# A change to a kernel

A Trainium2 kernel in Tile for eight cores. Each change is traced through the code before it is run; then its result is given, and at the end why.

## The reference

~~~python
import math
import jax, jax.numpy as jnp
from jax import lax
import numpy as np
D_MODEL = 1024
BATCH = 1
SEQ = 2048
DEPTH = 1
D_CONV = D_MODEL
CONV_K = 3
D_SSM = D_MODEL
SSM_HEAD_DIM = 64
SSM_HEADS = D_SSM // SSM_HEAD_DIM
SSM_GROUPS = 2
HEADS_PER_GROUP = SSM_HEADS // SSM_GROUPS
D_STATE = 128
SSM_CONV_K = 4
CHUNK = 128
SSM_CONV_DIM = D_SSM + 2 * SSM_GROUPS * D_STATE
D_MIX = D_CONV + D_SSM
IN_COLS = 3 * D_CONV + D_SSM + SSM_CONV_DIM + SSM_HEADS
D_FF = 4 * D_MODEL
EPS = 1e-6
kernel_name = "hybrid_shortconv_ssd_parallel_groups"
def _rmsnorm(x, g):
    xf = x.astype(jnp.float32)
    y = xf * lax.rsqrt(jnp.mean(xf * xf, axis=-1, keepdims=True) + EPS)
    return (y * g.astype(jnp.float32)).astype(x.dtype)
def _causal_depthwise_conv(u, w):
    k, ch = w.shape
    return lax.conv_general_dilated(
        u, w[:, None, :].astype(u.dtype), window_strides=(1,), padding=[(k - 1, 0)],
        dimension_numbers=("NWC", "WIO", "NWC"), feature_group_count=ch)
def _ssd_chunked(x, dt, a, b, c):
    bsz, t = x.shape[:2]
    nc = t // CHUNK
    g, e, p, n = SSM_GROUPS, HEADS_PER_GROUP, SSM_HEAD_DIM, D_STATE
    xdt = (x * dt[..., None]).reshape(bsz, nc, CHUNK, g, e, p)
    adt = (dt * a).reshape(bsz, nc, CHUNK, g, e).transpose(0, 1, 3, 4, 2)
    bc = b.reshape(bsz, nc, CHUNK, g, n)
    cc = c.reshape(bsz, nc, CHUNK, g, n)
    cs = jnp.cumsum(adt, axis=-1)
    mask = jnp.tril(jnp.ones((CHUNK, CHUNK), dtype=bool))
    seg = jnp.where(mask, cs[..., :, None] - cs[..., None, :], -jnp.inf)
    decay_ls = jnp.exp(seg)
    scores = jnp.einsum("bclgn,bcsgn->bcgls", cc, bc)
    m = scores[:, :, :, None] * decay_ls
    y_diag = jnp.einsum("bcgels,bcsgep->bclgep", m, xdt)
    decay_to_end = jnp.exp(cs[..., -1:] - cs)
    states = jnp.einsum("bclgn,bcgel,bclgep->bcgepn", bc, decay_to_end, xdt)
    chunk_decay = jnp.exp(cs[..., -1])
    def step(carry, inp):
        s_c, d_c = inp
        return carry * d_c[..., None, None] + s_c, carry
    init = jnp.zeros((bsz, g, e, p, n), jnp.float32)
    _, prev = lax.scan(step, init, (jnp.moveaxis(states, 1, 0), jnp.moveaxis(chunk_decay, 1, 0)))
    prev = jnp.moveaxis(prev, 0, 1)
    y_off = jnp.einsum("bclgn,bcgepn,bcgel->bclgep", cc, prev, jnp.exp(cs))
    return (y_diag + y_off).reshape(bsz, t, SSM_HEADS, p)
def setup_float32(seed: int = 0) -> dict:
    key = jax.random.key(0)
    ks = jax.random.split(key, 20)
    f32 = jnp.float32
    nrm = lambda k, s, scale: jax.random.normal(k, s, f32) * scale
    gain = lambda k, s: 1.0 + 0.02 * jax.random.normal(k, s, f32)
    x = jax.random.normal(ks[0], (BATCH, SEQ, D_MODEL), f32)
    dt_min, dt_max = 1e-3, 1e-1
    u = jax.random.uniform(ks[6], (DEPTH, SSM_HEADS), f32)
    dt0 = jnp.exp(u * (math.log(dt_max) - math.log(dt_min)) + math.log(dt_min))
    dt_bias = dt0 + jnp.log(-jnp.expm1(-dt0))
    a_log = jnp.log(jax.random.uniform(ks[7], (DEPTH, SSM_HEADS), f32, 1.0, 16.0))
    return {
        "x": x,
        "norm_mix_pre": gain(ks[1], (DEPTH, D_MODEL)),
        "w_in": nrm(ks[2], (DEPTH, D_MODEL, IN_COLS), D_MODEL ** -0.5),
        "conv_a_w": nrm(ks[3], (DEPTH, CONV_K, D_CONV), CONV_K ** -0.5),
        "ssm_conv_w": nrm(ks[4], (DEPTH, SSM_CONV_K, SSM_CONV_DIM), SSM_CONV_K ** -0.5),
        "ssm_conv_b": nrm(ks[5], (DEPTH, SSM_CONV_DIM), 0.02),
        "dt_bias": dt_bias,
        "a_log": a_log,
        "d_skip": gain(ks[8], (DEPTH, SSM_HEADS)),
        "conv_out_norm": gain(ks[9], (DEPTH, D_CONV)),
        "ssm_out_norm": gain(ks[10], (DEPTH, D_SSM)),
        "w_out": nrm(ks[11], (DEPTH, D_MIX, D_MODEL), D_MIX ** -0.5),
        "norm_mix_post": gain(ks[12], (DEPTH, D_MODEL)),
        "norm_mlp_pre": gain(ks[13], (DEPTH, D_MODEL)),
        "w_up": nrm(ks[14], (DEPTH, D_MODEL, D_FF), D_MODEL ** -0.5),
        "w_down": nrm(ks[15], (DEPTH, D_FF, D_MODEL), D_FF ** -0.5),
        "norm_mlp_post": gain(ks[16], (DEPTH, D_MODEL)),
    }
def reference_float32(x, norm_mix_pre, w_in, conv_a_w, ssm_conv_w, ssm_conv_b, dt_bias, a_log, d_skip,
              conv_out_norm, ssm_out_norm, w_out, norm_mix_post, norm_mlp_pre, w_up, w_down,
              norm_mlp_post):
    bsz, t, _ = x.shape
    split_at = [D_CONV, 2 * D_CONV, 3 * D_CONV, 3 * D_CONV + D_SSM,
                3 * D_CONV + D_SSM + SSM_CONV_DIM]
    for i in range(DEPTH):
        h = _rmsnorm(x, norm_mix_pre[i])
        proj = jnp.einsum("btd,de->bte", h, w_in[i])
        x_a, c_a, b_a, z, xbc, dt_raw = jnp.split(proj, split_at, axis=-1)
        y_a = b_a * _causal_depthwise_conv(c_a * x_a, conv_a_w[i])
        y_a = _rmsnorm(y_a, conv_out_norm[i])
        xbc = _causal_depthwise_conv(xbc, ssm_conv_w[i]) + ssm_conv_b[i].astype(xbc.dtype)
        xbc = jax.nn.silu(xbc)
        xs, bs, cs_ = jnp.split(xbc, [D_SSM, D_SSM + SSM_GROUPS * D_STATE], axis=-1)
        xs = xs.reshape(bsz, t, SSM_HEADS, SSM_HEAD_DIM).astype(jnp.float32)
        bs = bs.reshape(bsz, t, SSM_GROUPS, D_STATE).astype(jnp.float32)
        cs_ = cs_.reshape(bsz, t, SSM_GROUPS, D_STATE).astype(jnp.float32)
        dt = jax.nn.softplus(dt_raw.astype(jnp.float32) + dt_bias[i].astype(jnp.float32))
        a = -jnp.exp(a_log[i].astype(jnp.float32))
        y_s = _ssd_chunked(xs, dt, a, bs, cs_) + d_skip[i].astype(jnp.float32)[:, None] * xs
        y_s = y_s.reshape(bsz, t, D_SSM) * jax.nn.silu(z.astype(jnp.float32))
        y_s = _rmsnorm(y_s.reshape(bsz, t, SSM_GROUPS, D_SSM // SSM_GROUPS),
                       ssm_out_norm[i].reshape(SSM_GROUPS, D_SSM // SSM_GROUPS))
        y_s = y_s.reshape(bsz, t, D_SSM).astype(x.dtype)
        mix = jnp.einsum("bte,ed->btd", jnp.concatenate([y_a, y_s], axis=-1), w_out[i])
        x = x + _rmsnorm(mix, norm_mix_post[i])
        h = _rmsnorm(x, norm_mlp_pre[i])
        f = jnp.square(jax.nn.relu(jnp.einsum("btd,df->btf", h, w_up[i])))
        f = jnp.einsum("btf,fd->btd", f, w_down[i])
        x = x + _rmsnorm(f, norm_mlp_post[i])
    return x
_first_inputs = setup_float32
def setup_float32(seed=0):
    import zlib
    import numpy as np
    out = dict(_first_inputs(seed))
    spreads = {}
    factors = {'ssm_conv_b': 3.595,
     'd_skip': 8.0,
     'conv_out_norm': 5.491,
     'ssm_out_norm': 5.501,
     'norm_mix_post': 3.878,
     'norm_mlp_pre': 4.113,
     'norm_mlp_post': 4.954}
    for name, (base, spread) in spreads.items():
        noise = np.random.default_rng([zlib.crc32(name.encode()), seed]).standard_normal(out[name].shape)
        drawn = base * np.exp(spread * noise) if base else spread * noise
        out[name] = __import__('jax').numpy.asarray(drawn.astype(out[name].dtype))
    for name, factor in factors.items():
        out[name] = (out[name] * factor).astype(out[name].dtype)
    return out
_narrow_inputs = setup_float32
def setup_float32(seed=0):
    out = dict(_narrow_inputs(seed))
    wider = {'d_skip': 5.22,
     'conv_out_norm': 4.34,
     'ssm_out_norm': 4.44,
     'norm_mix_post': 3.07,
     'norm_mlp_pre': 3.43,
     'norm_mlp_post': 4.14}
    for name, times in wider.items():
        mean = out[name].mean()
        out[name] = (mean + times * (out[name] - mean)).astype(out[name].dtype)
    return out
_drawn_inputs = setup_float32
def setup_float32(seed=0):
    import zlib
    import numpy as np
    out = dict(_drawn_inputs(seed))
    spreads = {}
    factors = {}
    for name, (base, spread) in spreads.items():
        noise = np.random.default_rng([zlib.crc32(name.encode()), seed]).standard_normal(out[name].shape)
        drawn = base * np.exp(spread * noise) if base else spread * noise
        out[name] = __import__('jax').numpy.asarray(drawn.astype(out[name].dtype))
    for name, factor in factors.items():
        out[name] = (out[name] * factor).astype(out[name].dtype)
    return out
def setup_inputs():
    return {k: jnp.asarray(v).astype(jnp.bfloat16) for k, v in setup_float32(0).items()}
def reference(**inputs):
    out = reference_float32(**{k: v.astype(jnp.float32) for k, v in inputs.items()})
    return jax.tree.map(lambda v: v.astype(jnp.bfloat16), out)
~~~

## The kernel

This version passes the check below.

~~~python
import ml_dtypes
import numpy as np
import concourse.bass as bass
from concourse import mybir
BF = mybir.dt.bfloat16
F32 = mybir.dt.float32
AF = mybir.ActivationFunctionType
ALU = mybir.AluOpType
G8 = [list(range(8))]
EPS = 1e-6
PE = mybir.EngineType.PE
def input_shard_spec():
    return {"x": (None, ("core_a", "core_b", "hbm"), None)}
def kernel(tc, ins, outs):
    nc = tc.nc
    V, S, P, T = nc.vector, nc.scalar, nc.gpsimd, nc.tensor
    pi = np.arange(128)
    blk_d = nc.inline_tensor(np.concatenate([(pi[:, None] % n == pi[None, :] % n) for n in (64, 32)], axis=1).astype(ml_dtypes.bfloat16), name="blk_tab")
    sel_d = nc.inline_tensor(np.eye(8, k=-1).astype(ml_dtypes.bfloat16), name="prev_tab")
    import contextlib
    es = contextlib.ExitStack()
    with es:
        cp = es.enter_context(tc.sbuf_pool(name="cp", bufs=1))
        wp = es.enter_context(tc.sbuf_pool(name="wp", bufs=13))
        e4p = es.enter_context(tc.sbuf_pool(name="e4p", bufs=11))
        e2p = es.enter_context(tc.sbuf_pool(name="e2p", bufs=7))
        sp = es.enter_context(tc.sbuf_pool(name="sp", bufs=3))
        pp = es.enter_context(tc.psum_pool(name="pp", bufs=8))
        es.enter_context(tc.manual_schedule(engines={PE}))
        def psf(shape, dt=F32):
            return pp.tile(shape, dt, name="ps", tag="ps")
        def e4(shape, dt, name):
            return e4p.tile(shape, dt, name=name, tag="e4")
        def e2(shape, dt, name):
            return e2p.tile(shape, dt, name=name, tag="e2")
        warm = e2([128, 512], BF, "warm")
        V.memset(warm[:], 0.0)
        S.preload_act_table_set("natural_log_exp_and_others")
        wps = psf([128, 512])
        def warmup(n):
            for _ in range(n):
                T.matmul(wps[:], lhsT=warm[:, 0:128], rhs=warm[:], start=True, stop=True)
        warmup(5)
        cst = cp.tile([128, 4, 128], BF, name="cst")
        ident, triu, strl, ones = (cst[:, i, :] for i in range(4))
        V.memset(ones, 1.0)
        def mask(out, op, sign):
            return P.affine_select(out=out, in_=ones, compare_op=op, fill=0.0, base=0, pattern=[[-sign, 128]], channel_multiplier=sign)
        mask(ident, ALU.is_equal, 1)
        NS = mybir.DependencyInfo(mybir.DependencyClass.NoSync, mybir.DependencyReason.DATA)
        SY = mybir.DependencyInfo(mybir.DependencyClass.Sync, mybir.DependencyReason.DATA)
        def after(later, earlier, why):
            tc.add_manual_dep(later.ins, earlier.ins.name, NS, reason=why)
        dg = e2([128, 2, 128], BF, "dg")
        sc2 = e2([128, 448], BF, "sc2")
        gm = sc2[:, 0:192].rearrange("p (r c) -> p r c", c=24)
        rrb = sc2[:, 192:448].rearrange("p (c t) -> p c t", c=2)
        a2o = e2([128, 8, 66], F32, "a2o")
        pr = e2([128, 8, 128], BF, "pr")
        a2i = e2([128, 8, 66], F32, "a2i")
        pf = e2([128, 8, 128], BF, "pf")
        prv = pr[:].rearrange("p a b -> p (a b)")
        gath = cp.tile([128, 8, 24], BF, name="gath")
        col = contextlib.ExitStack()
        cc1 = col.enter_context(tc.collective(replica_groups=G8, shared_outs=[gath[:], a2o[:], pr[:]], sems=3))
        xt = cp.tile([128, 2, 1024], BF, name="xt")
        x2d = ins["x"][0]
        prow = cp.tile([108, 128], BF, name="prow")
        for c in range(2):
            nc.sync.dma_start(out=xt[:, c, :], in_=x2d[c * 128:(c + 1) * 128, :])
            if c == 0:
                nc.sync.dma_start(out=prow[0:8, :], in_=ins["norm_mix_pre"][0].rearrange("(t c) -> t c", c=128))
        w_in = ins["w_in"][0].rearrange("(k p) e -> p k e", p=128)
        wz0 = wp.tile([128, 8, 512], BF, name="wz0", tag="w")
        rows, r0 = [], 8
        for nm in ("ssm_conv_w", "ssm_conv_b", "conv_a_w", "conv_out_norm", "norm_mlp_pre"):
            src = ins[nm][0]
            src = src.rearrange("k (t c) -> (k t) c", c=128) if len(src.shape) == 2 else src.rearrange("(t c) -> t c", c=128)
            n = src.shape[0]
            rows.append((prow[r0:r0 + n, :], src))
            r0 += n
        msk = cp.tile([128, 8, 1], BF, name="msk")
        sv = cp.tile([128, 3, 16], BF, name="sv")
        smalls = [(sv[:, i, :], ins[nm][0].partition_broadcast(128)) for i, nm in enumerate(("dt_bias", "a_log"))]
        smalls.append((msk[:, :, 0], sel_d[bass.ds(P.partition_id(), 1), :].partition_broadcast(128)))
        smalls += rows + [(sv[:, 2, :], ins["d_skip"][0].partition_broadcast(128))]
        last = None
        for o, i in smalls:
            d = P.dma_start(out=o, in_=i)
            if last is not None:
                after(d, last, "order of need")
            last = d
        GMP, CW, CB, AW, CON, GML = 0, 8, 56, 68, 92, 100
        gmix = cp.tile([128, 1024], BF, name="gmix")
        gson = cp.tile([128, 1024], BF, name="gson")
        wbc = wp.tile([128, 8, 512], BF, name="wbc", tag="w")
        wdt = cp.tile([128, 8, 16], BF, name="wdt")
        for k in range(0, 4, 2):
            nc.sync.dma_start(out=wz0[:, k:k + 2, :], in_=w_in[:, k:k + 2, 3072:3584])
        nc.sync.dma_start(out=wdt[:], in_=w_in[:, :, 5632:5648])
        for k in range(4, 8, 2):
            nc.sync.dma_start(out=wz0[:, k:k + 2, :], in_=w_in[:, k:k + 2, 3072:3584])
        for k in range(0, 4, 2):
            nc.sync.dma_start(out=wbc[:, k:k + 2, :], in_=w_in[:, k:k + 2, 5120:5632])
        after(mask(triu, ALU.is_ge, -1), last, "loads first")
        after(mask(strl, ALU.is_gt, 1), last, "loads first")
        def wchunk(src, behind=None):
            t = wp.tile([128, 4096], BF, name="w", tag="w")
            v = t[:].rearrange("p (a b) -> p a b", a=src.shape[1])
            d = nc.sync.dma_start(out=v, in_=src)
            if behind is not None:
                tc.add_manual_dep(d.ins, behind.ins.name, SY, reason="queue behind the exchange")
            return v
        def win(c0):
            return wchunk(w_in[:, :, c0:c0 + 512], tabs["send0"])
        w_out = ins["w_out"][0].rearrange("(k p) e -> p k e", p=128)
        w_up = ins["w_up"][0].rearrange("(k p) e -> p k e", p=128)
        w_dn = ins["w_down"][0].rearrange("(k p) e -> p k e", p=128)
        eps = cp.tile([128, 1], F32, name="eps")
        V.memset(eps[:], EPS)
        tabs = {}
        silus = []
        def rsq(out, ss, n, rows=128):
            if "reload" in tabs:
                tabs["rsq"] = S.activation(out, ss, AF.Abs_reciprocal_sqrt, bias=eps[:rows, :], scale=1.0 / n)
                after(tabs["rsq"], tabs["reload"], "table order")
                return tabs["rsq"]
            l = sp.tile(list(out.shape), F32, name="rsl", tag="rsl%d" % out.shape[-1], bufs=3 if out.shape[-1] == 1 else 1)
            ln = S.activation(l[:rows], ss, AF.Ln, bias=eps[:rows, :], scale=1.0 / n)
            tabs["rsq"] = S.activation(out, l[:rows], AF.Exp, scale=-0.5)
            return ln
        junk = cp.tile([128, 1024], BF, name="junk")
        ss1 = cp.tile([128, 2], F32, name="ss1")
        rs1 = cp.tile([128, 2], F32, name="rs1")
        evd, evb = [], []
        hR = e4([128, 8, 256], BF, "hR")
        pc = cp.tile([128, 108], F32, name="pc")
        pt0 = psf([128, 8], BF)
        def par(j):
            return pc[:, j:j + 1]
        for c in range(2):
            for hf in range(2):
                tp = psf([128, 4, 128], BF)
                for k in range(4):
                    kk = hf * 4 + k
                    T.transpose(tp[:, k, :], xt[:, c, kk * 128:(kk + 1) * 128], ident)
                if c == 0 and hf == 0:
                    T.transpose(pt0[:], prow[0:8, :], ident[:8, :8])
                    V.tensor_copy(pc[:, 0:8], pt0[:])
                if c and hf:
                    for k in range(4):
                        e = S.activation(hR[:, 4 + k, 128:256], tp[:, k, :], AF.Copy, scale=par(GMP + 4 + k))
                        evb.append(e)
                    continue
                evd.append(V.tensor_tensor(hR[:, hf * 4:hf * 4 + 4, c * 128:(c + 1) * 128], tp[:],
                                           pc[:, GMP + hf * 4:GMP + hf * 4 + 4].unsqueeze(2).broadcast_to([128, 4, 128]), ALU.mult))
        for c in range(2):
            S.activation(junk[:], xt[:, c, :], AF.Square, accum_out=ss1[:, c:c + 1])
            rsq(rs1[:, c:c + 1], ss1[:, c:c + 1], 1024)
            d = V.tensor_scalar_mul(dg[:, c, :], ident, rs1[:, c:c + 1])
            after(d, evd[2], "tokens first")
        for e in evb:
            after(e, tabs["rsq"], "tokens first")
        zs = e4([128, 2, 1024], BF, "zs")
        zp = [psf([128, 512]) for _ in range(2)]
        def zraw(c, k, k1):
            for kk in range(k, k1):
                T.matmul(zp[c][:], lhsT=hR[:, kk, c * 128:(c + 1) * 128], rhs=wz0[:, kk, :], start=(kk == 0), stop=(kk == 7))
        zraw(0, 0, 3)
        hT = cp.tile([128, 8, 260], BF, name="hT")
        rrow = psf([128, 2, 128])
        def normed():
            for c in range(2):
                T.matmul(rrow[:, c, :], lhsT=ones, rhs=dg[:, c, :], start=True, stop=True)
            S.copy(rrb, rrow[:])
            for c in range(2):
                n = V.tensor_tensor(hT[:, :, 3 + c * 128:131 + c * 128], hR[:, :, c * 128:(c + 1) * 128],
                                    rrb[:, c:c + 1, :].broadcast_to([128, 8, 128]), ALU.mult)
                if c == 0:
                    after(n, hl, "halo first")
                tabs["hT"] = n
        zraw(1, 0, 3)
        ph = psf([128, 1, 3])
        T.matmul(ph[:, 0, :], lhsT=ones, rhs=dg[:, 1, 125:128], start=True, stop=True)
        hal = cp.tile([128, 8, 3], BF, name="hal")
        hl = V.tensor_tensor(hal[:], hR[:, :, 253:256], ph[:].broadcast_to([128, 8, 3]), ALU.mult)
        inc = cc1.remote_dma_broadcast_einops(gath[:], hal[:].rearrange("p a b -> p (a b)"), remote_sem=cc1.sems[0], repeat="R p f -> S p R f")
        for k in range(4, 8, 2):
            d = nc.sync.dma_start(out=wbc[:, k:k + 2, :], in_=w_in[:, k:k + 2, 5120:5632])
            tc.add_manual_dep(d.ins, hl.ins.name, SY, reason="queue behind the exchange")
        tabs["send0"] = hl
        cc1.wait_inc(cc1.sems[0], inc, acquire=[gath[:]])
        normed()
        zraw(0, 3, 5)
        av = cp.tile([128, 16], F32, name="av")
        ae = S.activation(av[:], sv[:, 1, :], AF.Exp)
        after(ae, tabs["rsq"], "tokens first")
        V.tensor_scalar_mul(av[:], av[:], -1.0)
        pd = psf([128, 2, 16])
        for c in range(2):
            for k in range(8):
                T.matmul(pd[:, c, :], lhsT=hR[:, k, c * 128:(c + 1) * 128], rhs=wdt[:, k, :], start=(k == 0), stop=(k == 7))
        dv = cp.tile([128, 2, 16], F32, name="dv")
        dl = cp.tile([128, 2, 16], F32, name="dl")
        dt = cp.tile([128, 2, 16], F32, name="dt")
        adt = cp.tile([128, 2, 16], BF, name="adt")
        for c in range(2):
            dvs = V.scalar_tensor_tensor(dv[:, c, :], pd[:, c, :], rs1[:, c:c + 1], sv[:, 0, :], ALU.mult, ALU.add)
        after(tabs["hT"], dvs, "decay first")
        S.activation(dl[:], dv[:], AF.Abs)
        S.activation(dl[:], dl[:], AF.Exp, scale=-1.0)
        dln = S.activation(dl[:], dl[:], AF.Ln, bias=1.0)
        P.tensor_scalar(dt[:], dv[:], 0.0, 1.0, ALU.max, ALU.mult)
        P.tensor_tensor(dt[:], dt[:], dl[:], ALU.add)
        P.tensor_tensor(adt[:], dt[:], av[:].unsqueeze(1).broadcast_to([128, 2, 16]), ALU.mult)
        V.tensor_tensor(gm, gath[:], msk[:].broadcast_to([128, 8, 24]), ALU.mult)
        with nc.allow_low_precision(reason="one term is not zero"):
            red = V.tensor_reduce(hT[:, :, 0:3], gm.rearrange("p r (k c) -> p k c r", c=3), mybir.AxisListType.X, ALU.add)
        zraw(1, 3, 5)
        zraw(0, 5, 8)
        zraw(1, 5, 8)
        pt = psf([128, 108], BF)
        T.transpose(pt[:], prow[:], ident[:108, :108])
        after(V.tensor_copy(pc[:, 8:108], pt[:, 8:108]), red, "projections first")
        for c in range(2):
            zc = S.activation(zs[:, c, 0:512], zp[c][:], AF.Copy, scale=rs1[:, c:c + 1])
            after(zc, dln, "decay first")
        def proj(wv, col, n0=0, n=259):
            p = psf([128, 512])
            for k in range(8):
                T.matmul(p[:, 0:n], lhsT=wv[:, k, col:col + 128], rhs=hT[:, k, n0:n0 + n], start=(k == 0), stop=(k == 7))
            return p
        bT = cp.tile([128, 4, 256], BF, name="bT")
        xsT = e4([128, 8, 256], BF, "xsT")
        def conv4(p, t, dst):
            a = sp.tile([128, 256], F32, name="cv", tag="cv", bufs=6)
            tap = S.activation(a[:], p[:, 0:256], AF.Identity, bias=par(CB + t), scale=par(CW + t))
            if t in (0, 1):
                after(silus[2 * t], tap, "feed the taps first")
            for k in range(1, 4):
                tabs["tap"] = V.scalar_tensor_tensor(a[:], p[:, k:k + 256], par(CW + 12 * k + t), a[:], ALU.mult, ALU.add)
            sl_ = S.activation(dst, a[:], AF.Silu)
            after(sl_, tabs["exps"], "table order")
            silus.append(sl_)
        pbs = [psf([128, 512]) for _ in range(2)]
        for k0, k1 in ((0, 6), (6, 8)):
            for j in range(2):
                for k in range(k0, k1):
                    T.matmul(pbs[j][:, 0:259], lhsT=wbc[:, k, j * 128:(j + 1) * 128], rhs=hT[:, k, 0:259], start=(k == 0), stop=(k == 7))
        cs = psf([128, 7, 16])
        A, B = adt[:, 0, :], adt[:, 1, :]
        for i, terms in enumerate((
            [(triu, A)], [(triu, B)], [(ones, A)], [(strl, A)],
            [(strl, A), (ones, B)], [(strl, B)], [(ones, A), (ones, B)],
        )):
            for j, (l, r) in enumerate(terms):
                T.matmul(cs[:, i, :], lhsT=l, rhs=r, start=(j == 0), stop=(j == len(terms) - 1))
        ex = cp.tile([128, 7, 16], F32, name="ex")
        S.activation(ex[:], cs[:], AF.Exp)
        dec = [e4([128, 16, 128], BF, "dec%d" % c) for c in range(2)]
        adf = cp.tile([128, 2, 16], F32, name="adf")
        P.tensor_copy(adf[:], adt[:])
        def seg(c, h4):
            sg = psf([128, 4, 128])
            for i in range(4):
                h = h4 * 4 + i
                sl = sp.tile([128, 128], BF, name="sl", tag="sl", bufs=12)
                if i % 2:
                    sv_ = V.tensor_scalar_mul(sl[:], strl, adf[:, c, h:h + 1])
                    if c + h == 1:
                        after(sv_, red, "projections first")
                else:
                    P.tensor_scalar(sl[:], strl, adf[:, c, h:h + 1], 1.0, ALU.mult, ALU.mult)
                T.matmul(sg[:, i, :], lhsT=sl[:], rhs=triu, start=True, stop=True)
            tabs["exps"] = S.activation(dec[c][:, h4 * 4:h4 * 4 + 4, :], sg[:], AF.Exp)
        def zproj(w, hf, c):
            p = psf([128, 512])
            for k in range(8):
                T.matmul(p[:], lhsT=hT[:, k, 3 + c * 128:131 + c * 128], rhs=w[:, k, :], start=(k == 0), stop=(k == 7))
            sl_ = S.activation(zs[:, c, hf * 512:(hf + 1) * 512], p[:], AF.Silu)
            after(sl_, tabs["exps"], "table order")
            silus.append(sl_)
        def xsproj(w, j):
            conv4(proj(w, (j % 4) * 128), j, xsT[:, j, :])
        wx0, wx1, wz1 = win(4096), win(4608), win(3584)
        wl = [[win(o + hf * 512) for o in (0, 1024, 2048)] for hf in range(2)]
        d = nc.sync.dma_start(out=gson[:], in_=ins["ssm_out_norm"][0].partition_broadcast(128))
        tc.add_manual_dep(d.ins, tabs["send0"].ins.name, SY, reason="queue behind the exchange")
        d = nc.sync.dma_start(out=gmix[:], in_=ins["norm_mix_post"][0].partition_broadcast(128))
        tc.add_manual_dep(d.ins, tabs["send0"].ins.name, SY, reason="queue behind the exchange")
        for i in range(8):
            if i in (3, 6):
                pbs.append(proj(wbc, len(pbs) * 128))
            seg(i // 4, i % 4)
        for j in range(4):
            conv4(pbs[j], 8 + j, bT[:, j, :])
        for j in range(4):
            xsproj(wx0, j)
        sl_ = S.activation(zs[:, :, 0:512], zs[:, :, 0:512], AF.Silu)
        after(sl_, silus[3], "scores first")
        silus.append(sl_)
        xsproj(wx1, 4)
        xsproj(wx1, 5)
        scp = psf([128, 4, 128])
        btp = psf([128, 4, 128], BF)
        for c in range(2):
            for g in range(2):
                sl = slice(c * 128, (c + 1) * 128)
                T.matmul(scp[:, c * 2 + g, :], lhsT=bT[:, g, sl], rhs=bT[:, 2 + g, sl], start=True, stop=True)
                T.transpose(btp[:, c * 2 + g, :], bT[:, g, sl], ident)
        scm = cp.tile([128, 4, 128], BF, name="scm")
        V.tensor_tensor(scm[:], scp[:], cst[:, 1:2, :].broadcast_to([128, 4, 128]), ALU.mult)
        btok = cp.tile([128, 4, 128], BF, name="btok")
        S.copy(btok[:], btp[:])
        zproj(wz1, 1, 0)
        xsproj(wx1, 6)
        xsproj(wx1, 7)
        zproj(wz1, 1, 1)
        tabs["reload"] = S.preload_act_table_set("abs_reciprocal_sqrt_and_small")
        for sl_ in silus:
            after(tabs["reload"], sl_, "table order")
        yaT = e4([128, 8, 256], BF, "yaT")
        sqa = e4([128, 8, 256], BF, "sqa")
        yan = e4([128, 8, 256], BF, "yan")
        def conva(j):
            wa, wc, wb = wl[j // 4]
            col = (j % 4) * 128
            pa = proj(wa, col, 1, 258)
            xa = sp.tile([128, 260], BF, name="xa", tag="xa", bufs=2)
            S.copy(xa[:, 0:258], pa[:, 0:258])
            pcx = proj(wc, col, 1, 258)
            u = sp.tile([128, 260], BF, name="u", tag="u", bufs=2)
            uu = V.tensor_tensor(u[:, 0:258], xa[:, 0:258], pcx[:, 0:258], ALU.mult)
            if j == 0:
                after(uu, tabs["tap"], "xs first")
            if j == 3:
                after(uu, tabs["scan"], "scan first")
            yield
            a = sp.tile([128, 256], F32, name="cva", tag="cv", bufs=6)
            tap = S.activation(a[:], u[:, 0:256], AF.Copy, scale=par(AW + j))
            if j == 7:
                after(tap, tabs["ysT"], "out projection first")
            for k in range(1, 3):
                V.scalar_tensor_tensor(a[:], u[:, k:256 + k], par(AW + 8 * k + j), a[:], ALU.mult, ALU.add)
            pb = proj(wb, col, 3, 256)
            V.tensor_tensor(yaT[:, j, :], a[:], pb[:, 0:256], ALU.mult)
            tabs["sqa"] = S.activation(sqa[:, j, :], yaT[:, j, :], AF.Square)
            P.tensor_scalar(yan[:, j, :], yaT[:, j, :], par(CON + j), 1.0, ALU.mult, ALU.mult)
            yield
        cv = [conva(j) for j in range(8)]
        next(cv[0])
        xst = e4([128, 2, 1024], BF, "xst")
        xdt = e4([128, 2, 1024], BF, "xdt")
        xde = {i: e2([128, 1024], BF, "xde%d" % i) for i in (1, 2, 0)}
        xsd = e4([128, 2, 1024], BF, "xsd")
        ez = e4([128, 2, 1024], BF, "ez")
        def hv(t):
            return t.rearrange("p (h q) -> p h q", q=64)
        def hb(t):
            return t.unsqueeze(2).broadcast_to([128, 16, 64])
        V.tensor_copy(a2i[:, :, 64:66], ex[:, 6, :].rearrange("p (a b) -> p a b", b=2))
        V.memset(pf[:, 0, :], 0.0)
        wde = cp.tile([128, 2, 16], F32, name="wde")
        V.tensor_tensor(wde[:], dt[:], ex[:, 4:6, :], ALU.mult)
        for c in range(2):
            tp = psf([128, 1024], BF)
            for j in range(8):
                T.transpose(tp[:, j * 128:(j + 1) * 128], xsT[:, j, c * 128:(c + 1) * 128], ident)
            xd = V.tensor_tensor(hv(xde[1 + c][:]), hv(tp[:]), hb(wde[:, c, :]), ALU.mult)
            S.copy(xst[:, c, :], tp[:])
        for c in range(2):
            xi = V.tensor_tensor(hv(xdt[:, c, :]), hv(xst[:, c, :]), hb(dt[:, c, :]), ALU.mult)
            after(xi, xd, "states first")
        P.tensor_tensor(hv(xde[0][:]), hv(xdt[:, 0, :]), hb(ex[:, 3, :]), ALU.mult)
        for c in range(2):
            P.tensor_tensor(hv(xsd[:, c, :]), hv(xst[:, c, :]), hb(sv[:, 2, :]), ALU.mult)
        for c in range(2):
            for g in range(2):
                d = dec[c][:, g * 8:(g + 1) * 8, :]
                mi = (P if c == 1 else V).tensor_tensor(d, d, scm[:, c * 2 + g:c * 2 + g + 1, :].broadcast_to([128, 8, 128]), ALU.mult)
                if c == 0:
                    after(mi, xd, "states first")
        for c in range(2):
            P.tensor_tensor(hv(ez[:, c, :]), hv(zs[:, c, :]), hb(ex[:, c, :]), ALU.mult)
        sab = e2([128, 1024], BF, "sab")
        def states():
            for g in range(2):
                gs = slice(g * 512, (g + 1) * 512)
                p = psf([128, 512])
                T.matmul(p[:], lhsT=btok[:, g, :], rhs=xde[1][:, gs], start=True, stop=False)
                T.matmul(p[:], lhsT=btok[:, 2 + g, :], rhs=xde[2][:, gs], start=False, stop=True)
                S.copy(a2i[:, g * 4:(g + 1) * 4, 0:64].bitcast(BF), p[:].rearrange("p (a b) -> p a b", b=128))
            inc = cc1.remote_dma_broadcast_einops(a2o[:], a2i[:], remote_sem=cc1.sems[1], rearrange="R p S f -> S p R f")
            tabs["send1"] = cc1.last_trigger
            cc1.wait_inc(cc1.sems[1], inc, acquire=[a2o[:]])
            run = e4([128, 8, 128], F32, "run")
            a2b = a2o[:, :, 0:64].bitcast(BF)
            with tc.high_priority():
                V.tensor_copy(run[:, 1, :], a2b[:, 0, :])
                for k in range(1, 7):
                    for h in range(2):
                        q = slice(h * 64, (h + 1) * 64)
                        sc = V.scalar_tensor_tensor(run[:, k + 1, q], run[:, k, q], a2o[:, k, 64 + h:65 + h], a2b[:, k, q], ALU.mult, ALU.add)
                tabs["scan"] = sc
                S.copy(pf[:, 1:5, :], run[:, 1:5, :])
                S.copy(pf[:, 5:8, :], run[:, 5:8, :])
                inc = cc1.remote_dma_broadcast_einops(pr[:], pf[:], remote_sem=cc1.sems[2], rearrange="R p S f -> S p R f")
                tabs["send2"] = cc1.last_trigger
                cc1.wait_inc(cc1.sems[2], inc, acquire=[pr[:]])
            col.close()
        def substates():
            for g in range(2):
                gs = slice(g * 512, (g + 1) * 512)
                p = psf([128, 512])
                T.matmul(p[:], lhsT=btok[:, g, :], rhs=xde[0][:, gs], start=True, stop=True)
                S.copy(sab[:, gs], p[:])
            P.tensor_tensor(hv(xde[1][:]), hv(prv), hb(ex[:, 2, :]), ALU.mult)
            P.tensor_tensor(sab[:], sab[:], xde[1][:], ALU.add)
        ylz = e4([128, 2, 1024], BF, "ylz")
        def ylocal(c, g):
            gs = slice(g * 512, (g + 1) * 512)
            p = psf([128, 512])
            for i in range(8):
                h = g * 8 + i
                T.matmul(p[:, i * 64:(i + 1) * 64], lhsT=dec[c][:, h, :], rhs=xdt[:, c, h * 64:(h + 1) * 64], start=True, stop=True)
            yy = V.tensor_tensor(ylz[:, c, gs], p[:], xsd[:, c, gs], ALU.add)
            after(yy, tabs["scan"], "scan first")
            P.tensor_tensor(ylz[:, c, gs], ylz[:, c, gs], zs[:, c, gs], ALU.mult)
        ysT = e4([128, 8, 256], BF, "ysT")
        ssy = cp.tile([128, 4], F32, name="ssy")
        rsy = cp.tile([128, 4], F32, name="rsy")
        def yoff(c, g):
            gs = slice(g * 512, (g + 1) * 512)
            p = psf([128, 512])
            T.matmul(p[:], lhsT=bT[:, 2 + g, c * 128:(c + 1) * 128], rhs=(sab[:, gs] if c else prv[:, gs]), start=True, stop=True)
            y = sp.tile([128, 512], BF, name="y", tag="y", bufs=4)
            V.tensor_tensor(y[:], p[:], ez[:, c, gs], ALU.mult)
            V.tensor_tensor(y[:], y[:], ylz[:, c, gs], ALU.add)
            i = c * 2 + g
            S.activation(junk[:, 0:512], y[:], AF.Square, accum_out=ssy[:, i:i + 1])
            rsq(rsy[:, i:i + 1], ssy[:, i:i + 1], 512)
            V.scalar_tensor_tensor(y[:], y[:], rsy[:, i:i + 1], gson[:, gs], ALU.mult, ALU.mult)
            return y
        def ytr(c, g, y):
            tp = psf([128, 4, 128], BF)
            for j in range(4):
                T.transpose(tp[:, j, :], y[:, j * 128:(j + 1) * 128], ident)
            tabs["ysT"] = S.copy(ysT[:, g * 4:(g + 1) * 4, c * 128:(c + 1) * 128], tp[:])
        ys = {}
        for j in range(8):
            for _ in cv[j]:
                pass
            if j == 1:
                states()
                wo = {}
                for i in (2, 3):
                    wo[i] = wchunk(w_out[:, i * 4:(i + 1) * 4, :], tabs["send1"])
            if j == 2:
                ylocal(0, 0)
                substates()
            if j == 3:
                ylocal(0, 1)
            if j == 4:
                ylocal(1, 0)
                next(cv[5])
                ys[0, 0] = yoff(0, 0)
                ys[0, 1] = yoff(0, 1)
            if j == 5:
                ylocal(1, 1)
            if j == 6:
                next(cv[7])
                ys[1, 0] = yoff(1, 0)
                ys[1, 1] = yoff(1, 1)
                ytr(0, 0, ys[0, 0])
                ytr(0, 1, ys[0, 1])
                after(tabs["sqa"], tabs["ysT"], "out projection first")
        for i in (0, 1):
            wo[i] = wchunk(w_out[:, i * 4:(i + 1) * 4, :], tabs["send2"])
        wu = [wchunk(w_up[:, :, i * 512:(i + 1) * 512]) for i in range(8)]
        x2 = [e4([128, 1024], F32, "x2_%d" % c) for c in range(2)]
        h2 = e4([128, 2, 1024], BF, "h2")
        h2T = e4([128, 8, 256], BF, "h2T")
        ssm = cp.tile([128, 2, 2], F32, name="ssm")
        ssh = cp.tile([128, 2, 2], F32, name="ssh")
        st = cp.tile([128, 2, 4], F32, name="st")
        mix = {}
        def mixys(c, hf):
            p = mix[c, hf] = psf([128, 512])
            for j in range(8):
                T.matmul(p[:], lhsT=ysT[:, j, c * 128:(c + 1) * 128], rhs=wo[2 + j // 4][:, j % 4, hf * 512:(hf + 1) * 512],
                         start=(j == 0), stop=(j == 7))
        pya = {}
        def mixya(c, hf, j0=0, j1=8):
            if j0 == 0:
                pya[c, hf] = psf([128, 512])
            p = pya[c, hf]
            q = slice(hf * 512, (hf + 1) * 512)
            for j in range(j0, j1):
                T.matmul(p[:], lhsT=yan[:, j, c * 128:(c + 1) * 128], rhs=wo[j // 4][:, j % 4, q], start=(j == 0), stop=(j == 7))
            if j1 < 8:
                return
            ms = sp.tile([128, 512], F32, name="ms", tag="rl", bufs=2)
            mc = S.copy(ms[:], mix[c, hf][:])
            if c == 1:
                after(mc, tabs["h2"], "tile 0 first")
            V.scalar_tensor_tensor(x2[c][:, q], p[:], ra[:, c:c + 1], ms[:], ALU.mult, ALU.add)
            S.activation(junk[:, 0:512], x2[c][:, q], AF.Square, accum_out=ssm[:, c, hf:hf + 1])
            V.tensor_tensor(x2[c][:, q], x2[c][:, q], gmix[:, q], ALU.mult)
        def mixn(c):
            V.tensor_tensor(st[:, c, 0:1], ssm[:, c, 0:1], ssm[:, c, 1:2], ALU.add)
            rsq(st[:, c, 1:2], st[:, c, 0:1], 1024)
            for hf in range(2):
                q = slice(hf * 512, (hf + 1) * 512)
                V.scalar_tensor_tensor(x2[c][:, q], x2[c][:, q], st[:, c, 1:2], xt[:, c, q], ALU.mult, ALU.add)
                S.activation(junk[:, 0:512], x2[c][:, q], AF.Square, accum_out=ssh[:, c, hf:hf + 1])
            V.tensor_tensor(st[:, c, 2:3], ssh[:, c, 0:1], ssh[:, c, 1:2], ALU.add)
            rsq(st[:, c, 3:4], st[:, c, 2:3], 1024)
            tabs["h2"] = tabs["rsq"]
            V.tensor_scalar_mul(h2[:, c, :], x2[c][:], st[:, c, 3:4])
        def h2tr(c):
            for hf in range(2):
                tp = psf([128, 4, 128], BF)
                for k in range(4):
                    kk = hf * 4 + k
                    T.transpose(tp[:, k, :], h2[:, c, kk * 128:(kk + 1) * 128], ident)
                V.tensor_tensor(h2T[:, hf * 4:hf * 4 + 4, c * 128:(c + 1) * 128], tp[:],
                                pc[:, GML + hf * 4:GML + hf * 4 + 4].unsqueeze(2).broadcast_to([128, 4, 128]), ALU.mult)
        mixys(0, 0)
        mixys(0, 1)
        mixya(0, 0, 0, 7)
        psa = psf([128, 2])
        for c in range(2):
            for j in range(8):
                T.matmul(psa[:, c:c + 1], lhsT=sqa[:, j, c * 128:(c + 1) * 128], rhs=ones[:, 0:1], start=(j == 0), stop=(j == 7))
        ra = cp.tile([128, 2], F32, name="ra")
        rsq(ra[:], psa[:], 1024)
        mixya(0, 0, 7, 8)
        for g in range(2):
            ytr(1, g, ys[1, g])
        mixya(0, 1)
        mixn(0)
        mixys(1, 0)
        mixya(1, 0)
        mixys(1, 1)
        mixya(1, 1, 0, 2)
        h2tr(0)
        mixya(1, 1, 2, 8)
        mixn(1)
        fT = [wp.tile([128, 16, 256], BF, name="fT%d" % i, tag="w") for i in range(2)]
        def up(f0, nf, t0, nt):
            p = psf([128, nf, nt])
            for i in range(nf):
                f = f0 + i
                for k in range(8):
                    T.matmul(p[:, i, :], lhsT=wu[f // 4][:, k, (f % 4) * 128:(f % 4) * 128 + 128], rhs=h2T[:, k, t0:t0 + nt], start=(k == 0), stop=(k == 7))
            r = sp.tile([128, nf, nt], F32, name="rl", tag="rl", bufs=2)
            S.activation(r[:], p[:], AF.Relu)
            V.tensor_tensor(fT[f0 // 16][:, f0 % 16:f0 % 16 + nf, t0:t0 + nt], r[:], r[:], ALU.mult)
        for f in range(0, 16, 4):
            up(f, 4, 0, 128)
        h2tr(1)
        up(16, 4, 0, 128)
        wd = [wchunk(w_dn[:, i * 4:(i + 1) * 4, :]) for i in range(8)]
        for f in range(0, 20, 4):
            up(f, 4, 128, 128)
        for f in range(20, 32, 2):
            up(f, 2, 0, 256)
        so = cp.tile([128, 6, 2], F32, name="so")
        sob = cp.tile([128, 6, 1], BF, name="sob")
        ob = e4([128, 2048], BF, "ob")
        x2p = [e4([128, 1024], F32, "x2p%d" % c) for c in range(2)]
        gmk = e4([128, 768], BF, "gmk")
        blk = e2([128, 2, 128], BF, "blk")
        nc.sync.dma_start(out=blk[:], in_=blk_d[:, :].rearrange("p (a b) -> p a b", a=2))
        pieces = ((0, 64), (64, 64), (128, 32), (160, 32), (192, 32), (224, 32))
        for G, o in ((2, 0), (4, 512)):
            w = 1024 // G
            for g in range(G):
                nc.sync.dma_start(out=gmk[g * 128 // G:(g + 1) * 128 // G, o:o + w],
                                  in_=ins["norm_mlp_post"][0, g * w:(g + 1) * w].partition_broadcast(128 // G))
        for t0, n in pieces:
            w, c, tt = n * 8, t0 // 128, t0 % 128
            for g in range(128 // n):
                nc.sync.dma_start(out=x2p[c][g * n:(g + 1) * n, tt * 8:tt * 8 + w], in_=x2[c][tt:tt + n, g * w:(g + 1) * w])
        ev = [wp.tile([128, 8, 512], BF, name="ev", tag="w") for _ in range(2)]
        ev += [e4([128, 8, 256], BF, "ev") for _ in range(4)]
        nsub = (1, 2, 2, 2, 2, 4)
        fin = contextlib.ExitStack()
        cc2 = fin.enter_context(tc.collective(replica_groups=G8, shared_outs=[e[:] for e in ev], sems=sum(nsub)))
        outv = outs[0][0].rearrange("(r c) f -> c r f", c=256)
        def down_mm(t0, n, p, k0, k1):
            w = n * 8
            for k in range(k0, k1):
                for g in range(128 // n):
                    T.matmul(p[g * n:(g + 1) * n, 0:w], lhsT=fT[k // 16][:, k % 16, t0:t0 + n], rhs=wd[k // 4][:, k % 4, g * w:(g + 1) * w],
                             start=(k == 0), stop=(k == 31), skip_group_check=True)
        def down_fin(i, t0, n, p):
            w, c, o = n * 8, t0 // 128, t0 % 128 * 8
            pb = psf([128, 1])
            T.matmul(pb[:], lhsT=blk[:, int(n == 32), :], rhs=sob[:, i, :], start=True, stop=True)
            rsq(so[:, i, 1:2], pb[:], 1024)
            t = sp.tile([128, 512], F32, name="ot", tag="yl", bufs=2)
            go = 512 if n == 32 else 0
            V.tensor_tensor(t[:, 0:w], p[:, 0:w], gmk[:, go:go + w], ALU.mult)
            src = ob[:, t0 * 8:t0 * 8 + w]
            V.scalar_tensor_tensor(src, t[:, 0:w], so[:, i, 1:2], x2p[c][:, o:o + w], ALU.mult, ALU.add)
            G, m = 128 // n, nsub[i]
            for b in range(m):
                ps = slice(b * 128 // m, (b + 1) * 128 // m)
                sem = cc2.sems[sum(nsub[:i]) + b]
                inc = cc2.remote_dma_broadcast_einops(ev[i][ps], src[ps], remote_sem=sem, repeat="R p f -> S p R f")
                cc2.wait_inc(sem, inc, acquire=[ev[i][ps]])
            for g in range(G):
                (S if i == 5 and g % 2 else nc.sync).dma_start(out=outv[t0:t0 + n, :, g * w:(g + 1) * w], in_=ev[i][g * n:(g + 1) * n])
        prevp = None
        for i, (t0, n) in enumerate(pieces):
            p = psf([128, 512])
            ks = 7 if n == 32 else 4
            down_mm(t0, n, p, 0, ks)
            if prevp:
                down_fin(*prevp)
            down_mm(t0, n, p, ks, 32)
            with nc.allow_low_precision(reason="rounded once, after the fp32 sum"):
                S.activation(junk[:, 0:n * 8], p[:, 0:n * 8], AF.Square, accum_out=sob[:, i, :])
            prevp = (i, t0, n, p)
        down_fin(*prevp)
        fin.close()
~~~

## The check

Each version is built for the chip and then run in the instruction-level simulator with its race detector on. The run must end, and the outputs must be finite and agree with the reference within bounds. A version can fail by a data race, a semaphore race, a deadlock, NaN or inf, wrong values, a read of memory that it has not written, or a refusal by the build. The simulator fills memory that was never written with NaN and refuses most reads of bytes that still belong to an earlier tile. Tile gives a tile its slot at its first write; tiles of one tag take their slots in the order in which the code first writes them, while other ready work may be reordered; a deadlock over slots is found when the kernel is built.

## Change 1, to the kernel above

~~~diff
--- before.py
+++ after.py
@@ -243,10 +243,16 @@
             after(sl_, tabs["exps"], "table order")
             silus.append(sl_)
         pbs = [psf([128, 512]) for _ in range(2)]
-        for k0, k1 in ((0, 6), (6, 8)):
-            for j in range(2):
-                for k in range(k0, k1):
-                    T.matmul(pbs[j][:, 0:259], lhsT=wbc[:, k, j * 128:(j + 1) * 128], rhs=hT[:, k, 0:259], start=(k == 0), stop=(k == 7))
+        early = 4
+        def pb01(j, k, n0, n1):
+            T.matmul(pbs[j][:, n0:n1], lhsT=wbc[:, k, j * 128:(j + 1) * 128], rhs=hT[:, k, n0:n1], start=(k == 0), stop=(k == 7), skip_group_check=True)
+        for k in range(early):
+            pb01(0, k, 3, 259)
+        for k in range(early):
+            pb01(0, k, 0, 3)
+        for j, k0, k1 in ((0, early, 6), (1, 0, 6), (0, 6, 8), (1, 6, 8)):
+            for k in range(k0, k1):
+                pb01(j, k, 0, 259)
         cs = psf([128, 7, 16])
         A, B = adt[:, 0, :], adt[:, 1, :]
         for i, terms in enumerate((
~~~

### Trace

1. The diff has one hunk, with these parts.
 - `early = 4` is a Python constant.
 - `pb01(j, k, n0, n1)` issues one matmul into `pbs[j][:, n0:n1]` (tag `ps`, one bank per tile). It takes `wbc[:, k, ...]` as stationary and `hT[:, k, n0:n1]` as moving operand, with `start=(k == 0)`, `stop=(k == 7)` and `skip_group_check=True`.
 - The first new loop covers `pbs[0]`, k 0..3, columns 3:259.
 - The second new loop covers `pbs[0]`, k 0..3, columns 0:3.
 - The third covers columns 0:259 in the order (0, 4..5), (1, 0..5), (0, 6..7), (1, 6..7).
 - The replaced loop ran (0, 0..5), (1, 0..5), (0, 6..7), (1, 6..7), always on 0:259.
 - No semaphore, pool or tag changes.

2. Operands. For columns 3:259 the moving operand is `hT[:, k, 3:259]`, 256 bf16 columns. For 0:3 it is 3 columns, and for 0:259 it is 259. The output is F32, so 0:259 takes 1036 bytes of a 2048-byte bank, and column 3 starts at byte 12, a multiple of 4. The stationary slice is 128 columns wide, so M is 128 and every write covers all four quadrants. `wbc` for k 0..3 comes from the two early loads, and for k 4..7 from the two loads behind `hl`. All operands are legal and their shapes agree.

3. Who writes the bytes of `hT` before the first new read? `normed()` writes `hT[:, :, 3 + c * 128:131 + c * 128]` for c 0 and 1, which is columns 3..258. `red` writes `hT[:, :, 0:3]`. The first new loop reads only 3:259 and so needs only the two `normed` writes. The second loop and everything after it read 0:3 and need `red`. Both writers precede the reads in the code, and Tile derives a wait for each. No unwritten or stale byte is read, and this suspicion closes.

4. Could the new order cause a slot deadlock? The two `pbs` tiles are made on the same line as before. `pbs[0]` is first written by `pb01(0, 0, 3, 259)`. `pbs[1]` is first written by `pb01(1, 0, 0, 259)`. `cs` is written after both. The first-write order within tag `ps` is therefore unchanged: pbs[0], pbs[1], cs. PE is under `manual_schedule`, so its queue follows the code. The early matmuls wait on less than before, and the first matmul on 0:3 waits on `red`. `red` waits on `gm`, which waits on the exchange; none of these waits on a `pbs` matmul. There is no cycle.

5. Could the bank be accessed by two engines at once? While these matmuls run, only TensorE touches the bank of `pbs[0]`. Its readers are the `conv4` instructions, traced after the `seg` loop, and they depend on the last matmul. No collision arises here.

6. The accumulation state of `pbs[0]`, traced by hand. The Trainium skill's PSUM page states that a matmul with the first flag clears the written-bits, not the data, over the whole 2 KiB bank in the quadrants written. A matmul without it adds where the bit is set and overwrites where the bit is clear. Let Wk denote the product for contraction tile k.
 - `pb01(0, 0, 3, 259)` has start True. It clears the bits of all 512 columns, writes W0 to 3..258 and sets bits 3..258.
 - `pb01(0, 1..3, 3, 259)` find those bits set and add. Columns 3..258 hold W0+W1+W2+W3.
 - `pb01(0, 0, 0, 3)` has k == 0, so start is True again. It clears the bits of all 512 columns, writes W0 to columns 0..2 and sets bits 0..2. Columns 3..258 still hold their four-term sum, but their bits are now clear.
 - `pb01(0, 1..3, 0, 3)` add into 0..2, which hold W0+..+W3.

7. Does anything restore bits 3..258 before they are needed? The next instruction into this bank is `pb01(0, 4, 0, 259)`, with start False. At columns 0..2 the bits are set, so W4 is added. At columns 3..258 the bits are clear, so W4 overwrites W0+..+W3 and sets the bits. Then k=5, 6 and 7 add. The final contents are W0+..+W7 in columns 0..2 and only W4+..+W7 in columns 3..258.

8. Might the passing code contradict this reading by reusing `start=True` in a shared bank? In `pd`, all eight k of c=0 finish before c=1 starts, so a cleared bit is never needed again. `cs`, `psa` and `up` likewise finish one group before the next. `down_mm` interleaves groups over k, but on partitions `g * n` with n 64 or 32, which are disjoint quadrants. None of them resumes a group after another `start` in the same bank and quadrant, whereas the new code does.

9. Does anything stop this at build time? Nothing here does, and in the simulator `skip_group_check=True`, passed on every `pb01` call, waives the check on groups; the same argument appears in `down_mm`. The chip raises no error either, since the PSUM page says such a clear gives wrong numbers silently. The simulator follows the written-bits, so the loss appears there.

10. `pbs[1]`: k 0..5 then 6..7, all on 0:259 with one `start`. It sits in its own bank, which no other `start` touches in between, so it stays correct.

11. How far does the damage reach? `conv4(pbs[0], 8, bT[:, 0, :])` makes the B rows of group 0. Half of the 1024-long contraction is missing for all 256 own tokens. `bT[:, 0, :]` feeds `scp` (scores) and `btp` (states), hence `scm`, the exchanged states and the SSM output of heads 0..7 on every core. The values stay finite, because every word was written by a matmul.

12. Weighing. The operands, readiness, slots and collisions all close. The second `start` in the bank of `pbs[0]` loses W0..W3 on every schedule, as PE order is fixed. The skip term through `d_skip` dilutes the error, but half a projection is far beyond rounding. The forecast is finite, wrong outputs.

Verdict before the run: it gives wrong values (chance of passing: 4 in 100).

### Result

The version gave wrong values.

~~~text
AssertionError: relative error 4.124602e-02 > 2e-2
assert 0.04124601993980812 < 0.02
~~~

## Trying a fix

Steps 6 and 7 found it: the second `start` in the bank of `pbs[0]`, from `pb01(0, 0, 0, 3)`. The message's relative error 0.0412 over the bound 2e-2 is the finite, wrong output they imply. A repair must leave that bank one `start`.

~~~diff
--- before.py
+++ after.py
@@ -246,5 +246,5 @@
         early = 4
         def pb01(j, k, n0, n1):
-            T.matmul(pbs[j][:, n0:n1], lhsT=wbc[:, k, j * 128:(j + 1) * 128], rhs=hT[:, k, n0:n1], start=(k == 0), stop=(k == 7), skip_group_check=True)
+            T.matmul(pbs[j][:, n0:n1], lhsT=wbc[:, k, j * 128:(j + 1) * 128], rhs=hT[:, k, n0:n1], start=(k == 0 and n1 == 259), stop=(k == 7), skip_group_check=True)
         for k in range(early):
             pb01(0, k, 3, 259)
~~~

The wide `pb01(0, 0, 3, 259)` clears the whole bank's bits, so the first matmul on 0:3 overwrites without a flag and leaves the bits of 3:259 set; k 4..7 then add everywhere. `pbs[1]` keeps its one `start`. The new risk is that the unflagged first write to 0:3 is taken as a read of bytes from the slot's earlier tile. The written-bits are followed, so this weighs little. Queue order and slots stay as they were. Chance of passing: 88 in 100.

The patched version passed the check.

The pass confirms that one `start` for `pbs[0]` ends the wrong values and that the unflagged first write to 0:3 is accepted; the patched version was not run on a chip. The patch cures the fault, adds no wait and gives up no part of the split. "must leave that bank one `start`" is too strict: on trn2, zeroing the tile with VectorE and passing no `start` also serves. The `start` argument could equally be set at the calls.

## Why change 1 failed

The deciding rule is the one on the Trainium skill's PSUM page: a flagged matmul clears bits over the whole bank, and an unflagged one overwrites wherever a bit is clear. Before the change each `pbs` bank had one `start`, on 0:259, with every later matmul on the same columns, so no open sum lost its bits. A chip would be harmed too: the page measured this loss on trn2, with no error raised.

The trace in hindsight. Steps 6 and 7 decided it, and both hold. The result settles the doubt in step 12 whether the skip term would dilute the error below the bound: it did not, at about twice the limit. Step 9's point that no build check stops the version also held, since the run reached the comparison. The patched version keeps `skip_group_check=True` and passes, so the waived check was not the source of the fault.

To carry over. When a matmul group is split by columns within one PSUM bank, check on trn2 that no `start` is issued in that bank and quadrant while the sum of another part is still open; otherwise the next matmul without `start` on that part overwrites its partial sum. Finishing one part before the next begins is safe, and so is, with `skip_group_check=True` as here, a `start` on only the first matmul issued there, or zeroing the tile with VectorE and passing no `start`.
